# A change to a kernel

A Trainium2 kernel in raw Bass. Each change is traced through the code before it is run; then its result is given, and at the end why.

## The inputs

From the reference program:

~~~python
D_MODEL = 1024
BATCH = 1
SEQ = 256
DEPTH = 2
N_HEADS = 16
HEAD_DIM = D_MODEL // N_HEADS
MOBA_BLOCK = 256
MOBA_TOPK = 3
Q_CHUNK = 32
ROPE_THETA = 10000.0
RWKV_HEAD = 64
RWKV_HEADS = D_MODEL // RWKV_HEAD
DECAY_LORA = 64
AAA_LORA = 64
GATE_LORA = 128
LNX_EPS = 64e-5
D_FF = ((8 * D_MODEL // 3 + 127) // 128) * 128
CONV_WIDTH = 3
N_MIXERS = 2
N_ATTN_LAYERS = (DEPTH + N_MIXERS - 1) // N_MIXERS
N_RWKV_LAYERS = DEPTH // N_MIXERS
RMS_EPS = 1e-6
_first_inputs = first_inputs
_narrow_inputs = first_inputs
CHUNK = 64
Q_BLOCK = 128
MEM_LEN = 256
ROPE_THETA_2 = 500000.0
LN_EPS = 1e-5
DEEPNORM_ALPHA = (2.0 * DEPTH) ** 0.25
DEEPNORM_BETA = (8.0 * DEPTH) ** -0.25
DIFF_HEADS = 8
DIFF_HEAD_DIM = 64
DIFF_ROPE_DIM = DIFF_HEAD_DIM // 4
MLA_HEADS = 8
MLA_Q_RANK = 256
MLA_KV_RANK = 256
MLA_ROPE_DIM = 32
MLA_NOPE_DIM = 96
MLA_V_DIM = 128
IDX_HEADS = 16
IDX_DIM = 64
IDX_ROPE_DIM = IDX_DIM // 4
IDX_TOPK_MAX = 256
MEM_HEADS = 4
N_GROUPS = 4
EXPERTS_PER_GROUP = 4
def setup_inputs(seed=0):
    out = dict(first_inputs(seed))
    for name, value in second_inputs(seed + 1).items():
        if name != "x":
            out[name + "_2"] = value
    return out
def setup_inputs(seed=0):
    import zlib
    import numpy as np
    out = dict(_drawn_inputs(seed))
    spreads = {}
    factors = {'a_lambda_2': 8.0,
     'a_subln_g_2': 8.0,
     'b_q_norm_g_2': 8.0,
     'b_kv_norm_g_2': 8.0,
     'moe_b_group_2': 8.0,
     'moe_b_expert_2': 8.0}
    for name, (base, spread) in spreads.items():
        noise = np.random.default_rng([zlib.crc32(name.encode()), seed]).standard_normal(out[name].shape)
        drawn = base * np.exp(spread * noise) if base else spread * noise
        out[name] = jnp.asarray(drawn.astype(out[name].dtype))
    for name, factor in factors.items():
        out[name] = (out[name] * factor).astype(out[name].dtype)
    return out
~~~

## The kernel

This version passes the check below. Parts that the changes do not touch are left out, as marked.

~~~python
import math
from collections import namedtuple
from contextlib import ExitStack, contextmanager
import numpy as np
import concourse.bass as bass
from concourse import mybir
F32 = mybir.dt.float32
F32R = mybir.dt.float32r
I32 = mybir.dt.int32
ALU = mybir.AluOpType
ACT = mybir.ActivationFunctionType
AX = mybir.AxisListType.X
P = 128
SEQ = 256
D = 1024
T = SEQ // P
# ... lines 17 to 19 left out
FT = F_FF // P
# ... lines 21 to 30 left out
NCH = SEQ // CHUNK
# ... lines 32 to 36 left out
MASKED = -1e30
TAKEN = -3e38
# ... lines 39 to 43 left out
BLK = 2048
# ... lines 45 to 57 left out
        self.sem, self.base, self.count = sem, 0, 0
    def up(self, step=1, runs=1):
        self.count += step * runs
        return self.sem
    def at(self, n):
        return self.base + n
def build_program(nc, d, out):
    with ExitStack() as ctx:
        def sb(name, shape, dt=F32):
            return ctx.enter_context(nc.sbuf_tensor(name, shape, dt))
        ring = sb("ring", [P, SLOTS, UNIT])
        h = sb("h", [P, T, D])
        xT = sb("xT", [P, KD, SEQ])
        rows = sb("rows", [P, 2, D])
        ident = sb("ident", [P, P])
        cols = sb("cols", [P, N_COLS])
        mask = sb("mask", [P, T, SEQ])
# ... lines 75 to 77 left out
        stat = sb("stat", [P, 128])
# ... lines 79 to 84 left out
        def open_part():
            space = ExitStack()
            n = len(PARTS[len(parts)])
            parts.append((space, space.enter_context(nc.sbuf_tensor(f"arena{len(parts)}_{opened[0]}", [P, n, BLK], F32))))
# ... lines 89 to 101 left out
        def bank(b):
            return ps[:, b, :]
        def blk(i):
            return span(i, i + 1)
        def fill(pe, n, b=7):
            wide = ident[:].rearrange("p (o f) -> p o f", o=1).broadcast_to([P, 2, P])
            for _ in range(n):
                pe.matmul(bank(b)[:, 0:2 * P].rearrange("p (o f) -> p o f", o=2), ident[:], wide, start=True, stop=True, skip_group_check=True)
# ... lines 110 to 116 left out
        def sig(name):
# ... lines 118 to 127 stand in the diff
            eng.wait_ge(s.sem, s.count)
# ... lines 129 to 163 left out
        def stream(block, n, ahead=None):
# ... lines 165 to 185 left out
        def row_stats(dve, t, c):
            return dve.bn_stats(bn[:, t, c, :], h[:, t, c * 512:(c + 1) * 512])
        def add_residual(dve, t, c, scale, product):
            x = h[:, t, c * 512:(c + 1) * 512]
            link(dve, "dve_step", dve.scalar_tensor_tensor(x, x, scale, product, ALU.mult, ALU.add))
            return row_stats(dve, t, c)
        def scale_rows_by_parts(dve):
            rows_in = sig("rows_loaded")
            for bias in unscaled:
                dve.wait_ge(rows_in.sem, rows_in.base)
                for t in range(T):
                    link(dve, "dve_step", dve.tensor_tensor(h[:, t, :], h[:, t, :], rows[:, 0, :], ALU.mult))
# ... lines 198 to 200 left out
                        link(dve, "dve_step", dve.tensor_tensor(h[:, t, :], h[:, t, :], rows[:, 1, :], ALU.add))
# ... lines 202 to 210 left out
        def mean_squares(dve, x, first):
            if first:
                for t in range(T):
                    dve.wait_ge(sig(f"x_loaded{t}").sem, 16)
                    for c in range(2):
                        ins = row_stats(dve, t, c)
                link(dve, "dve_step", ins)
            for t in range(T):
                ins = dve.bn_aggr(mv[:, t, :], bn[:, t, :, :])
            link(dve, "dve_step", ins)
            ms_ready = sig("mean_square")
# ... lines 222 to 224 left out
                link(dve, "dve_step", dve.tensor_tensor(ms, mean, mean, ALU.mult))
# ... lines 226 to 259 left out
        def norm_pe(pe, norm, place, after):
            ready, tp = [sig("normed_dve"), sig("normed_act")], sig("transposed")
            for f in range(2):
                for t in range(T):
                    if norm.kind != "rows":
                        pe.wait_ge(ready[t].sem, ready[t].at(f + 1))
                    for k in range(4 * f, 4 * f + 4):
                        ins = pe.transpose(place(k)[:, t * P:(t + 1) * P], norm.src[:, t, k * P:(k + 1) * P], ident[:])
                        if t == T - 1 and k in after:
                            ins.then_inc(tp.up(after[k]), after[k])
        def split_place(k):
            return bank(2 + k)[:, 0:SEQ] if k < 6 else bank(k)[:, SEQ:2 * SEQ]
        SPLIT_AFTER = {0: 1, 1: 1, 2: 1, 3: 1, 7: 4}
# ... lines 273 to 276 left out
        def from_rows(x, scale=None):
# ... lines 278 to 305 left out
        def split_norm(kind, gain, bias=None, z=None, first=False):
            if kind == "ln":
                unscaled.append(bias is not None)
            return Norm(kind, gain, bias, z if kind == "rms" else h, first)
        def norm(kind, gain, bias=None, z=None):
            norm = Norm(kind, gain, bias, z if kind == "rms" else h, False)
# ... lines 312 to 341 stand in the diff
            with new_block() as block:
                ms_ready, root, inv_ready, rows_in, done = sig("mean_square"), sig("row_root"), sig("inverse_ready"), sig("rows_loaded"), sig("rows_done")
# ... lines 344 to 349 left out
                def _(dve):
# ... lines 351 to 360 left out
                    for f, c in enumerate(row_halves()):
                        dve.wait_ge(centred.sem, centred.at(f + 2))
                        dve.scalar_tensor_tensor(h[:, 1, c], h[:, 1, c], rstd[:, 1:2], rows[:, 1, c], ALU.mult, ALU.add).then_inc(done.up(), 1)
                @block.sync
                def _(sp):
                    stored = sig("stored")
                    for n, (t, c) in enumerate([(0, slice(0, D))] + [(1, c) for c in row_halves()]):
# ... lines 368 to 385 stand in the diff
                def evacuate(e):
                    def body(eng):
                        for n, (s, o, t, f) in enumerate(jobs):
# ... lines 389 to 395 stand in the diff
                            else:
                                ins = eng.tensor_copy(q, i) if scale is None else eng.tensor_scalar(q, i, scale, None, ALU.mult)
                            ins.then_inc(free[e].up(), 1)
# ... lines 399 to 404 stand in the diff
            a = tmp[:, 0:heads * rot].rearrange("p (a f) -> p a f", a=heads)
# ... lines 406 to 410 left out
            link(dve, "dve_step", dve.tensor_tensor(b[:, :, half:rot], v[:, :, 0:half], wide(sin[:, half:rot]), ALU.mult))
# ... lines 412 to 422 left out
        def split_operands(bufs, width):
            close_part()
            with ExitStack() as space:
                opened[0] += 1
                yield [[space.enter_context(nc.sbuf_tensor(f"{name}_{x}{opened[0]}", shape, F32R))[:] for x in "hl"]
                       for name, shape in (("x", [P, KD, SEQ]), ("w", [P, bufs, width]))]
            open_part()
        BUFS = 4
        EVAC_AT = BUFS - 1
        def split_projection(block, j0, units, src, xs, ws, act_evac, dve_evac, act_first=None, act_between=None, dve_between=None, norm=None):
            x_high, x_split, high, split, used = (sig(x) for x in ("x_high", "x_split", "weights_high", "weights_split", "chunk_used"))
# ... lines 434 to 441 left out
            def _(act):
                def split_weights(q):
# ... lines 444 to 448 left out
                    if q >= BUFS:
                        act.wait_ge(used.sem, used.at(q - BUFS + 1))
# ... lines 451 to 456 stand in the diff
                        norm_act(act, norm)
# ... lines 458 to 474 left out
            def _(dve):
# ... lines 476 to 483 left out
                for q in range(n):
# ... lines 485 to 493 left out
                    if dve_between is not None:
                        dve_between(dve, q)
# ... lines 496 to 501 stand in the diff
                pe.wait_ge(x_split.sem, x_split.at(q + 1))
            elif q < KD and q % 2 == 0:
                pe.wait_ge(x_split.sem, x_split.at(q // 2 + 1))
            pe.wait_ge(split.sem, split.at(q + 1))
        def project(units, dest=None, src=None, rotary=None, residual=None, row_src=(), loads_due=None, norm=None, act_aside=None, dve_aside=None):
            src = xT if src is None else src
            j0 = next_unit(units)
            with split_operands(BUFS, COLS) as (xs, ws), new_block() as block:
                used, evac, tail = sig("chunk_used"), sig("act_evacuated"), sig("rows_finished")
# ... lines 511 to 524 stand in the diff
                    apart = KD * units - (BUFS if residual is not None else 0)
                    for q in range(apart):
                        u, k = q // KD, q % KD
                        chunk_ready(pe, q, norm)
                        if u >= 2 and k == 0:
                            pe.wait_ge(evac.sem, evac.at(T * (u - 1)))
                        for t in range(T):
                            last = rows_of(q, t)
                        last.then_inc(used.up(), 1)
                    if residual is not None:
                        for t in range(T):
                            for q in range(apart, KD * units):
                                if t == 0:
                                    chunk_ready(pe, q, norm)
# ... lines 539 to 545 stand in the diff
                    if residual is not None and u == units - 1:
                        load_root(act)
                    if residual is None:
                        act.wait_ge(used.sem, used.at(KD * (u + 1)))
                        for t in range(T):
                            act.copy(dest(u, t), bank(T * (u % 2) + t)).then_inc(evac.up(), 1)
                def dve_evac(dve, u, t):
                    if residual is not None:
                        if u < units - 1:
                            dve.wait_ge(used.sem, used.at(KD * (u + 1)))
                        else:
                            dve.wait_ge(tail.sem, tail.at(t + 1))
                        add_residual(dve, t, u, residual, bank(T * (u % 2) + t))
                    elif rotary is not None and rotary(u) is not None:
                        heads, dh, at, rot, cos, sin, tmp = rotary(u)
                        if j0 == 0 and u == 0:
# ... lines 562 to 569 stand in the diff
                    pe.wait_ge(free.sem, free.at(n + m // 2 - 3))
                for k in range(KD):
                    last = pe.matmul(bank((n + m // 2) % 4)[:, (m % 2) * SEQ:(m % 2 + 1) * SEQ], w[:, k, m * P:(m + 1) * P],
# ... lines 573 to 576 left out
        def project_features(src, dst, units=2, act_aside=None, dve_aside=None, norm=None):
            j0 = next_unit(units)
            with split_operands(BUFS, COLS) as (xs, ws), new_block() as block:
# ... lines 580 to 593 stand in the diff
                        if u >= 2 and k == 0:
                            pe.wait_ge(evac.sem, evac.at(2 * (u - 1)))
# ... lines 596 to 598 left out
                        last.then_inc(used.up(), 1)
# ... lines 600 to 605 left out
                def on_the_side(dve, q):
# ... lines 607 to 616 left out
                    if q == KD * units - 1:
                        for x in asides:
                            for _ in x:
# ... lines 620 to 625 stand in the diff
            pT = work[1][:, 0:1024].rearrange("p (b c s) -> p b c s", b=2, c=4)
            nmax, sums, rs = (stat[:, a:a + 8].rearrange("p (b t) -> p b t", b=4) for a in (0, 8, 16))
            width = (P if masked else SEQ, SEQ)
# ... lines 629 to 633 left out
            with new_block() as block:
                s_mm, p_mm, o_mm = sig("scores_ready"), sig("transposed"), sig("product_ready")
                s_out, m_ready, p_ready = sig("scores_copied"), sig("max_ready"), sig("probs_ready")
# ... lines 637 to 643 stand in the diff
                                pe.wait_ge(s_out.sem, s_out.at(T * (i + group - ns)))
# ... lines 645 to 659 left out
                        if i >= MIX:
                            m = i - MIX
                            pe.wait_ge(pT_ready.sem, pT_ready.at(m + 1))
                            if m >= 2:
                                pe.wait_ge(o_out.sem, o_out.at(m - 1))
                            for c, (t, kt) in enumerate(tiles):
                                last = pe.matmul(bank(o_bank[m % 2])[:, t * dv:(t + 1) * dv], pT[:, m % 2, c, :], v(m, kt), start=(kt == 0), stop=(kt == width[t] // P - 1))
                            last.then_inc(o_mm.up(), 1)
                @block.vector
                def _(dve):
                    if masked:
                        dve.wait_ge(mask_in.sem, mask_in.count)
                    for i in range(maps + MIX):
                        if i < maps:
                            b = i % 4
# ... lines 675 to 694 left out
                                link(dve, "dve_step", dve.tensor_scalar(rs[:, b, :], rs[:, b, :], nlam[:], None, ALU.mult))
# ... lines 696 to 706 left out
                def _(act):
                    for i in range(maps + TURN):
                        if i >= TURN:
# ... lines 710 to 714 left out
                            act.copy(pT[:, m % 2, 0:n, :], bank(p_bank[m % 2])[:, 0:total].rearrange("p (c s) -> p c s", c=n)).then_inc(pT_ready.up(), 1)
                        if i < maps:
                            b = i % 4
                            if i >= 4:
                                act.wait_ge(o_out.sem, o_out.at(i - 3))
                            for t in range(T):
                                max_out = s_out if masked else m_ready
# ... lines 722 to 727 stand in the diff
        with new_block() as block:
# ... lines 729 to 734 left out
# ... lines 735 to 740 stand in the diff
            for o, i in [(cos0[:], d["cos0"]), (sin0[:], d["sin0"])]:
                sp.dma_start(o, i).then_inc(rotary_in.up(16), 16)
            sp.dma_start(mask[:], d["causal"]).then_inc(mask_in.up(16), 16)
# ... lines 744 to 814 left out
        def ffn_stage(n_units, layer, norm, row_src=(), ahead=()):
# ... lines 816 to 819 left out
            with ExitStack() as space:
                def parts_of(name, shape):
                    return [space.enter_context(nc.sbuf_tensor(f"{name}_{x}{layer}", shape, F32R))[:] for x in "hl"]
# ... lines 823 to 838 left out
                with new_block() as block:
                    x_ready, high, split, used = (sig(x) for x in ("x_split", "weights_high", "weights_split", "chunk_used"))
                    biased, conv_ready, act_ready, hid_made, hid_high, hid_ready = (sig(x) for x in ("gate_biased", "conv_ready", "gate_active", "hidden_made", "hidden_high", "hidden_ready"))
                    rows_in, ahead_in, summed = sig("rows_loaded"), sig("ahead_loaded"), sig("rows_finished")
                    def wait_used(eng, u, c):
# ... lines 844 to 850 stand in the diff
# ... lines 851 to 879 left out
                    def _(act):
                        def split_chunk(u, c):
# ... lines 882 to 884 left out
# ... lines 885 to 890 stand in the diff
                            norm_x_act(act, norm, xs, k)
                        for n, r in enumerate(row_src):
                            act.dma_start(rows[:, n, :], r.rearrange("(o f) -> o f", o=1).broadcast_to([P, D])).then_inc(rows_in.up(16), 16)
                        for u in range(n_units + 1):
                            b = u % 2
                            if u < n_units:
# ... lines 897 to 906 left out
                                for f in range(2):
                                    ft = 2 * u + f
                                    act.activation(conv[:, b, f, :], g[:, f, :], ACT.Identity, bias=col("conv_b", layer * FT + ft),
                                                   scale=col("conv_w", (layer * 3 + 2) * FT + ft)).then_inc(biased.up(), 1)
# ... lines 911 to 923 left out
                    def _(dve):
# ... lines 925 to 958 left out
                        for t in range(T):
                            for c in range(2):
# ... lines 961 to 966 stand in the diff
# ... lines 967 to 975 left out
        def rwkv():
# ... lines 977 to 1010 left out
            with new_block() as block:
                mix_ready, mm, evac = [sig(f"mix_ready_{x}") for x in "wagkrv"], sig("product_ready"), sig("act_evacuated")
# ... lines 1013 to 1017 left out
                @block.vector
# ... lines 1019 to 1024 stand in the diff
                        if x == "v":
                            dve.wait_ge(mm.sem, mm.at(A_HID + 1))
                        for k in range(KD):
                            dve.scalar_tensor_tensor(mixes[x][:, k, :], xx[:, k, :], col("mu", mu_of[x] * KD + k), xT[:, k, :], ALU.mult, ALU.add).then_inc(mix_ready[n].up(), 1)
                    dve.wait_ge(mix_ready[5].sem, mix_ready[5].at(KD))
                    dve.wait_ge(c_in.sem, c_in.at(64))
                    dve.wait_ge(evac.sem, evac.at(W_OUT + 4))
# ... lines 1032 to 1090 left out
                    def up(n, wo, hid):
                        for f in range(4):
                            pe.wait_ge(evac.sem, evac.at(n + f - 3))
                            for m in range(2):
                                c = (2 * f + m) * P
                                last = pe.matmul(bank((n + f) % 4)[:, m * SEQ:(m + 1) * SEQ], wo[:, c:c + P], hid, start=True, stop=True)
                            last.then_inc(mm.up(), 1)
# ... lines 1098 to 1225 left out
            def pairs(q):
# ... lines 1227 to 1232 left out
            def nt_out(q):
# ... lines 1234 to 1240 stand in the diff
                                         "state_ready", "state_updated", "y_copied", "z_ready", "z_turned", "z_gated", "masks_made")}
                out_done = sig("rows_finished")
                powers_ready, powers_copied, x_ready, x_added = ([sig(x + str(q)) for q in range(2)] for x in ("powers_ready", "powers_copied", "x_ready", "x_added"))
                def wait(eng, name, count):
                    eng.wait_ge(n[name].sem, n[name].at(count))
# ... lines 1246 to 1438 left out
                def _(dve):
# ... lines 1440 to 1526 left out
                        dve.wait_ge(sig("row_root").sem, sig("row_root").at(c + 1))
# ... lines 1528 to 1532 left out
                    for t in range(T):
                        for u in range(2):
                            dve.wait_ge(out_done.sem, out_done.at(T * t + u + 1))
# ... lines 1536 to 1539 left out
                def _(sp):
# ... lines 1541 to 1546 stand in the diff
        def final_norm_act(act, q):
            if q == 1:
                ms_ready, root = sig("mean_square"), sig("row_root")
# ... lines 1550 to 1565 left out
        def differential():
# ... lines 1567 to 1575 left out
            with new_block() as block:
                sq, ms, root = sig("squares_ready"), sig("mean_square"), sig("row_root")
# ... lines 1578 to 1586 stand in the diff
                @block.vector
                def _(dve):
                    dve.wait_ge(sq.sem, sq.at(1))
                    link(dve, "dve_step", dve.tensor_reduce(stat[:, 0:16], blk(2).rearrange("p (a f) -> p a f", f=P), AX, ALU.add))
                    dve.tensor_scalar(stat[:, 0:16], stat[:, 0:16], 1.0 / P, LN_EPS, ALU.mult, ALU.add).then_inc(ms.up(), 1)
                    link(dve, "dve_step", dve.tensor_scalar(stat[:, 48:49], col("subln", 0), 1.0 - LAMBDA_INIT, None, ALU.mult))
# ... lines 1593 to 1598 stand in the diff
            o = tok(3)
# ... lines 1600 to 1603 left out
        def mixture(layer, gain, shift, store=None):
            row_src = (d["ln_g"][3 * layer + 2], d["ln_b"][3 * layer + 2])
# ... lines 1606 to 1650 left out
            with new_block() as block:
# ... lines 1652 to 1672 left out
                def at(i, u):
                    return i * EPG + u
# ... lines 1675 to 1684 left out
                def scale(dve):
# ... lines 1686 to 1688 left out
                def load_rows(act):
                    act.wait_ge(scaled.sem, scaled.at(1))
                    for n, r in enumerate(row_src):
                        act.dma_start(rows[:, n, :], r.rearrange("(o f) -> o f", o=1).broadcast_to([P, D])).then_inc(rows_in.up(16), 16)
                def gate_up_weights(j):
                    return ring[:, j % SLOTS, 0:DOWN_AT].rearrange("p (g k n) -> p g k n", g=2, k=KD)
                def down_weights(j):
# ... lines 1696 to 1702 stand in the diff
                        pe.wait_ge(copied.sem, copied.at(count))
                        for t in range(T):
                            last = pe.matmul(bank(4)[:, t * ROUTE:(t + 1) * ROUTE], xT[:, k, t * P:(t + 1) * P], col("route", (layer * KD + k) * ROUTE, ROUTE),
# ... lines 1706 to 1912 left out
                def _(dve):
# ... lines 1914 to 2022 left out
                    for n, (t, c) in enumerate(QUARTERS):
                        dve.wait_ge(summed.sem, summed.at(n + 1))
# ... lines 2025 to 2028 left out
# ... lines 2029 to 2034 stand in the diff
                    for n in range(SLOTS, EU + 1):
# ... lines 2036 to 2038 left out
                        if n > SLOTS:
                            sp.wait_ge(dn.sem, dn.at(n - SLOTS))
# ... lines 2041 to 2046 stand in the diff
            if store is None:
# ... lines 2048 to 2050 left out
        def sparse_mla():
            cin = blk(2)[:, 0:T * 640].rearrange("p (t f) -> p t f", t=T)
            kpad = blk(3)[:, 1024:2048].rearrange("p (t a f) -> p t a f", t=T, a=4)
            cT = blk(4)[:, 0:1024].rearrange("p (k s) -> p k s", k=4)
            kiT = blk(4)[:, 1024:1280]
            q_tok, qi_tok, v_tok = tok(5), tok(6), tok(7)
            qT, kT, qiT = fm(8), fm(9), xT
            j0 = next_unit(1)
            with new_block() as block:
                mm, ev, dv = sig("product_ready"), sig("act_evacuated"), sig("dve_evacuated")
                sq, ms, root, ready, tp = sig("row_stats"), sig("mean_square"), sig("row_root"), sig("normed"), sig("transposed")
                ss = stat[:, 0:4].rearrange("p (t a) -> p t a", t=T)
# ... lines 2063 to 2068 stand in the diff
                        for c in range(2):
                            for k in range(KD):
                                last = pe.matmul(bank(2 * t + c)[:, 0:B_IN // 2], xT[:, k, t * P:(t + 1) * P], w[:, k, halves[c]:halves[c + 1]], start=(k == 0), stop=(k == KD - 1))
# ... lines 2072 to 2084 left out
                def _(act):
                    for t in range(T):
                        for c in range(2):
                            act.wait_ge(mm.sem, mm.at(2 * t + c + 1))
                            act.copy(cin[:, t, halves[c]:halves[c + 1]], bank(2 * t + c)[:, 0:B_IN // 2]).then_inc(ev.up(), 1)
                    act.wait_ge(ev.sem, ev.at(4))
# ... lines 2091 to 2094 left out
                    act.activation(stat[:, 8:12], stat[:, 4:8], ACT.Sqrt).then_inc(root.up(), 1)
# ... lines 2096 to 2102 stand in the diff
                        link(dve, "dve_step", ins)
# ... lines 2104 to 2125 left out
                    for t in range(T):
# ... lines 2127 to 2147 stand in the diff
                                n += 1
# ... lines 2149 to 2188 left out
                def _(dve):
                    scale_rows(dve)
                    tmp = blk(4)[:, 1280:2048]
                    for t in range(T):
                        dve.wait_ge(ev.sem, ev.at(4))
                        link(dve, "dve_step", rope(dve, q_tok[:, t, :], 8, P, MLA_NOPE, MLA_ROPE, cosr[:, t, :], sinr[:, t, :], tmp))
# ... lines 2195 to 2201 stand in the diff
            with new_block() as block:
                mm, ev, summed = sig("product_ready"), sig("act_evacuated"), [sig("early_scores_summed"), sig("late_scores_summed")]
                found = [sig("early_keys_found"), sig("late_keys_found")]
# ... lines 2205 to 2210 stand in the diff
                            pe.wait_ge(ev.sem, ev.at(i - 3))
                        for t, (lo, hi) in enumerate(SUM):
# ... lines 2213 to 2224 left out
                def _(dve):
# ... lines 2226 to 2239 left out
                    for _ in range(TOPK // 8):
                        for t, (lo, hi) in enumerate(SUM):
                            dve.max(top8[:, t, :], left[:, lo:hi]).then_inc(found[t].up(), 1)
                        for t, (lo, hi) in enumerate(SUM):
                            dve.wait_ge(found[t].sem, found[t].count)
                            dve.match_replace(left[:, lo:hi], top8[:, t, :], left[:, lo:hi], TAKEN).then_inc(found[t].up(), 1)
                        for t in range(T):
# ... lines 2247 to 2252 stand in the diff
        first_attention()
# ... lines 2254 to 2262 left out
        mixture(0, *ln_cols(1))
# ... lines 2264 to 2269 stand in the diff
def _ffn_units(gate, up, down):
# ... lines 2271 to 2293 left out
    before, upto = (s_ < t_).astype(f), (s_ <= t_).astype(f)
# ... lines 2295 to 2342 left out
~~~

## The check

Each version is built for the chip and then run in the instruction-level simulator with its race detector on. The run must end, and the outputs must be finite and agree with the reference within bounds. A version can fail by a data race, a semaphore race, a deadlock, NaN or inf, wrong values, a read of memory that it has not written, or a refusal by the build. The simulator fills memory that was never written with NaN and refuses most reads of bytes that still belong to an earlier tile. The race detector takes semaphore waits and drains, with what follows from them, as order. Queue order serves between TensorE's matmuls and transposes, except in the row-tile case below; on another engine it does not order a compute instruction's write after an earlier compute instruction's read, whatever the distance. It also counts as data races, when nothing orders them, two engines on one PSUM bank and 32-partition quadrant, reads included; two matmuls from different row tiles of one tiling mode into one bank and quadrant; and two Pool instructions in which different Q7 cores both read or both write the same 16 partitions, the cores being counted from each operand's start partition. A wait on an engine's compute instruction covers its earlier compute instructions. Most reads of SBUF or PSUM bytes last written under another tensor's name are refused, padding included.

## Change 1, to the kernel above

~~~diff
--- before.py
+++ after.py
@@ -118,10 +118,20 @@
             if name not in signals:
                 signals[name] = Signal(ctx.enter_context(nc.semaphore(name)))
             return signals[name]
-        def new_block():
+        end, running, open_block = {}, [], ExitStack()
+        @contextmanager
+        def new_block(apart=False):
             for s in signals.values():
                 s.base = s.count
-            return nc.Block(no_gpsimd_drain=True)
+            if apart or not running:
+                close_block()
+                running.append(open_block.enter_context(nc.Block(no_gpsimd_drain=True)))
+            yield running[0]
+        def close_block():
+            open_block.close()
+            running.clear()
+        def until(s, n=None):
+            return s.sem, s.count if n is None else s.at(n)
         def link(eng, name, ins, step=1):
             s = sig(name)
             ins.then_inc(s.up(step), step)
@@ -312,30 +322,32 @@
             def place(k):
                 return bank(k // 2)[:, (k % 2) * SEQ:(k % 2 + 1) * SEQ]
             with new_block() as block:
-                tp = sig("transposed")
+                tp, from_act, from_dve = sig("transposed"), sig("x_from_act"), sig("x_from_dve")
                 @block.scalar
                 def _(act):
                     norm_act(act, norm)
                     for k in (0, 1, 4, 5):
                         act.wait_ge(tp.sem, tp.at((k | 1) + 1))
                         if bias is None:
-                            act.activation(xT[:, k, :], place(k), ACT.Copy, scale=gain[:, k:k + 1])
+                            act.activation(xT[:, k, :], place(k), ACT.Copy, scale=gain[:, k:k + 1]).then_inc(from_act.up(), 1)
                         else:
-                            act.activation(xT[:, k, :], place(k), ACT.Identity, bias=bias[:, k:k + 1], scale=gain[:, k:k + 1])
+                            act.activation(xT[:, k, :], place(k), ACT.Identity, bias=bias[:, k:k + 1], scale=gain[:, k:k + 1]).then_inc(from_act.up(), 1)
                 @block.vector
                 def _(dve):
                     norm_dve(dve, norm)
                     for k in (2, 3, 6, 7):
                         dve.wait_ge(tp.sem, tp.at((k | 1) + 1))
                         if bias is None:
-                            dve.tensor_scalar(xT[:, k, :], place(k), gain[:, k:k + 1], None, ALU.mult)
+                            ins = dve.tensor_scalar(xT[:, k, :], place(k), gain[:, k:k + 1], None, ALU.mult)
                         else:
-                            dve.tensor_scalar(xT[:, k, :], place(k), gain[:, k:k + 1], bias[:, k:k + 1], ALU.mult, ALU.add)
+                            ins = dve.tensor_scalar(xT[:, k, :], place(k), gain[:, k:k + 1], bias[:, k:k + 1], ALU.mult, ALU.add)
+                        ins.then_inc(from_dve.up(), 1)
                 @block.tensor
                 def _(pe):
-                    fill(pe, 3)
+                    fill(pe, 3, end["bank"])
                     norm_pe(pe, norm, place, {1: 2, 3: 2, 5: 2, 7: 2})
                     fill(pe, 4)
+            end.update(act=until(from_act), dve=until(from_dve))
             if kind != "rms":
                 unscaled.append(bias is not None)
         def norm_out(store):
@@ -368,18 +380,19 @@
                         sp.wait_ge(done.sem, done.at(n + 1))
                         sp.dma_start(store[t * P:(t + 1) * P, c], h[:, t, c]).then_inc(stored.up(16), 16)
                     sp.wait_ge(stored.sem, stored.at(16 * 3))
-        def transpose_all(pairs, scale=None):
+        def transpose_all(pairs, scale=None, late=False):
             with new_block() as block:
                 tp, free = sig("transposed"), [sig("act_evacuated"), sig("dve_evacuated")]
-                jobs = [(s, o, t, f) for s, o in pairs for t in range(T) for f in range(2)]
+                jobs = [(s, o, t, f) for f in range(2) for s, o in pairs for t in range(T)]
                 @block.tensor
                 def _(pe):
+                    pe.wait_ge(*end["turned"])
                     for n, (s, o, t, f) in enumerate(jobs):
-                        if n >= 8:
-                            pe.wait_ge(free[n % 2].sem, free[n % 2].at(n // 2 - 3))
+                        if n == (0 if late else 4):
+                            pe.wait_ge(*end["act"])
                         for k in range(4):
                             c = (4 * f + k) * P
-                            last = pe.transpose(bank(n % 8)[:, k * P:(k + 1) * P], s[:, t, c:c + P], ident[:])
+                            last = pe.transpose(bank((n + 4) % 8)[:, k * P:(k + 1) * P], s[:, t, c:c + P], ident[:])
                         last.then_inc(tp.up(), 1)
                     if len(jobs) < 8:
                         fill(pe, 3)
@@ -389,7 +402,7 @@
                             if n % 2 != e:
                                 continue
                             eng.wait_ge(tp.sem, tp.at(n + 1))
-                            i = bank(n % 8).rearrange("p (k s) -> p k s", k=4)
+                            i = bank((n + 4) % 8).rearrange("p (k s) -> p k s", k=4)
                             q = o[:, 4 * f:4 * f + 4, t * P:(t + 1) * P]
                             if e == 0:
                                 ins = eng.copy(q, i) if scale is None else eng.activation(q, i, ACT.Copy, scale=scale)
@@ -399,6 +412,7 @@
                     return body
                 block.scalar(evacuate(0))
                 block.vector(evacuate(1))
+            end.update(pe=until(tp), act=until(free[0]), dve=until(free[1]))
         def rope(dve, x, heads, dh, at, rot, cos, sin, tmp):
             half = rot // 2
             v = x.rearrange("p (a f) -> p a f", a=heads)[:, :, at:at + rot]
@@ -451,6 +465,8 @@
                     split_act(act, ws[0][:, q % BUFS, :], source(q), high)
                 if act_first is not None:
                     act_first(act)
+                if "pe" in end:
+                    act.wait_ge(*end["pe"])
                 if norm is not None:
                     if norm.first:
                         load_root(act)
@@ -496,6 +512,15 @@
                     evacuate(lambda u, k: dve_evac(dve, u, k // 2) if k in (0, 2) else None, q)
                 for t in range(T):
                     dve_evac(dve, units - 1, t)
+        def open_rows(pe, norm):
+            if norm.kind == "rows":
+                for x in ("rows", "act", "dve"):
+                    pe.wait_ge(*end[x])
+                norm_pe(pe, norm, split_place, SPLIT_AFTER)
+            else:
+                fill(pe, 3, end["bank"])
+                norm_pe(pe, norm, split_place, SPLIT_AFTER)
+                fill(pe, 2, 0)
         def chunk_ready(pe, q, norm):
             x_split, split = sig("x_split"), sig("weights_split")
             if norm is not None and q < KD:
@@ -511,14 +536,7 @@
                 rows_in = sig("rows_loaded")
                 @block.tensor
                 def _(pe):
-                    if norm is None:
-                        fill(pe, 5)
-                    elif norm.kind == "rows":
-                        norm_pe(pe, norm, split_place, SPLIT_AFTER)
-                    else:
-                        fill(pe, 3, 0)
-                        norm_pe(pe, norm, split_place, SPLIT_AFTER)
-                        fill(pe, 2, 0)
+                    open_rows(pe, norm)
                     def rows_of(q, t):
                         u, k = q // KD, q % KD
                         return three(pe, bank(T * (u % 2) + t), [x[:, k, t * P:(t + 1) * P] for x in xs], [w[:, q % BUFS, :] for w in ws], k == 0, k == KD - 1)
@@ -539,7 +557,10 @@
                                 last = rows_of(q, t)
                             last.then_inc(tail.up(), 1)
                         fill(pe, 4)
+                rows_free = end.get("dve")
                 def load_rows(sp):
+                    if row_src:
+                        sp.wait_ge(*rows_free)
                     for i, r in enumerate(row_src):
                         sp.dma_start(rows[:, i, :], r.rearrange("(o f) -> o f", o=1).broadcast_to([P, D])).then_inc(rows_in.up(16), 16)
                 def act_evac(act, u):
@@ -562,8 +583,13 @@
                             dve.wait_ge(sig("rotary_loaded").sem, 32)
                         dve.wait_ge(evac.sem, evac.at(T * u + t + 1))
                         link(dve, "dve_step", rope(dve, dest(u, t), heads, dh, at, rot, cos[:, t, :], sin[:, t, :], tmp))
+                        end["turned"] = until(sig("dve_step"))
                 split_projection(block, j0, units, src, xs, ws, act_evac, dve_evac, act_between=act_aside, dve_between=dve_aside, norm=norm)
                 stream(block, units if loads_due is None else loads_due, first_loads if j0 == 0 else load_rows)
+            if residual is None:
+                end.update(pe=until(used), act=until(evac), dve=until(sig("weights_split")), rows=until(sig("weights_split")))
+            else:
+                end.update(pe=until(tail), dve=until(sig("dve_step")), bank=7)
         def project_fm(pe, w, src, n, out_bank, free):
             for m in range(4):
                 if m % 2 == 0 and n + m // 2 >= 4:
@@ -580,14 +606,7 @@
                 used, evac = sig("chunk_used"), sig("act_evacuated")
                 @block.tensor
                 def _(pe):
-                    if norm is None:
-                        fill(pe, 5)
-                    elif norm.kind == "rows":
-                        norm_pe(pe, norm, split_place, SPLIT_AFTER)
-                    else:
-                        fill(pe, 3, 0)
-                        norm_pe(pe, norm, split_place, SPLIT_AFTER)
-                        fill(pe, 2, 0)
+                    open_rows(pe, norm)
                     for q in range(KD * units):
                         u, k = q // KD, q % KD
                         chunk_ready(pe, q, norm)
@@ -620,6 +639,7 @@
                                 pass
                 split_projection(block, j0, units, src, xs, ws, act_evac, lambda dve, u, t: None, act_between=act_aside, dve_between=on_the_side, norm=norm)
                 stream(block, units)
+            end.update(pe=until(used), act=until(evac), dve=until(sig("weights_split")), rows=until(sig("weights_split")))
         def attention(maps, q, k, v, dv, o, scale, masked, work, diff=False, halves=False):
             TURN, MIX = 2, 3
             s_sb = work[0].rearrange("p (b s) -> p b s", b=4)
@@ -637,7 +657,8 @@
                 pT_ready, o_out = sig("act_evacuated"), sig("dve_evacuated")
                 @block.tensor
                 def _(pe):
-                    fill(pe, 4)
+                    for x in ("act", "dve"):
+                        pe.wait_ge(*end[x])
                     for i in range(maps + MIX):
                         if i < maps and i % group == 0:
                             if i >= ns:
@@ -722,6 +743,8 @@
                                 act.wait_ge(max_out.sem, max_out.at(T * i + t + 1))
                                 x = s_sb[:, b, at[t]:at[t] + width[t]]
                                 act.activation(x, x, ACT.Exp, bias=nmax[:, b, t:t + 1], scale=-1.0 if masked else 1.0, accum_out=sums[:, b, t:t + 1]).then_inc(p_ready.up(), 1)
+            end.update(pe=until(o_mm), act=until(pT_ready), dve=until(o_out), rows=until(o_out))
+        end["bank"] = 0
         mask_in, x_in, ident_in, cols_in = sig("mask_loaded"), [sig(f"x_loaded{t}") for t in range(T)], sig("identity_loaded"), sig("columns_loaded")
         rotary_in, chunks_in = sig("rotary_loaded"), sig("first_chunks_loaded")
         pos["issued"] = SLOTS
@@ -735,6 +758,7 @@
             def _(act):
                 act.dma_start(ident[:], d["ident"]).then_inc(ident_in.up(16), 16)
                 act.dma_start(ring[:, 0, 0:2 * COLS], loads[0][:, 0:2 * COLS]).then_inc(chunks_in.up(16), 16)
+        close_block()
         def first_loads(sp):
             sp.dma_start(cols[:], d["cols"]).then_inc(cols_in.up(16), 16)
             sp.dma_start(ring[:, 0, 2 * COLS:KD * COLS], loads[0][:, 2 * COLS:KD * COLS]).then_inc(loaded[0].up(16), 16)
@@ -844,7 +868,7 @@
                         eng.wait_ge(used.sem, used.at(number[u, c] + 1))
                     @block.tensor
                     def _(pe):
-                        fill(pe, 3, 0)
+                        fill(pe, 3, end["bank"])
                         norm_pe(pe, norm, split_place, SPLIT_AFTER)
                         fill(pe, 4, 0)
                         def quarter(u, c, t, n):
@@ -885,6 +909,7 @@
                             if q >= bufs:
                                 act.wait_ge(used.sem, used.at(q - bufs + 1))
                             split_act(act, chunk(0, u, c), source(u, c), high)
+                        act.wait_ge(*end["pe"])
                         split_chunk(0, 0)
                         norm_act(act, norm)
                         for k in range(KD):
@@ -961,6 +986,9 @@
                                 dve.wait_ge(summed.sem, summed.at(2 * t + c + 1))
                                 add_residual(dve, t, c, 1.0, bank(4 + 2 * t + c))
                     stream(block, n_units)
+                end.update(pe=until(summed), dve=until(sig("dve_step")), bank=0)
+                if ahead:
+                    end.update(rows=until(ahead_in), act=until(sig("hidden_high")))
             open_part()
             open_part()
         def first_attention():
@@ -1019,6 +1047,7 @@
                 def _(dve):
                     def step(ins):
                         link(dve, "dve_step", ins)
+                    dve.wait_ge(*end["act"])
                     link(dve, "dve_step", dve.tensor_tensor(xx[:, :, 1:SEQ], xT[:, :, 0:SEQ - 1], xT[:, :, 1:SEQ], ALU.subtract))
                     link(dve, "dve_step", dve.tensor_scalar(xx[:, :, 0:1], xT[:, :, 0:1], -1.0, None, ALU.mult))
                     for n, x in enumerate("wagkrv"):
@@ -1234,7 +1263,7 @@
                 return bank(NT_BANK + q).rearrange("p (m w s) -> p m w s", m=GROUP, w=2)
             def x_out(q):
                 return bank(X_BANK + q)[:, 0:GROUP * 64].rearrange("p (m s) -> p m s", m=GROUP)
-            with new_block() as block:
+            with new_block(apart=True) as block:
                 c_in = sig("small_loaded")
                 n = {x: sig(x) for x in ("bk_turned", "bk_copied", "g_ready", "g_masked", "m_ready", "an_begun", "x_begun",
                                          "values_done", "rhs_ready", "rhs_copied0", "rhs_copied1", "u_ready", "u_copied", "y_ready",
@@ -1541,6 +1570,7 @@
                     wait(sp, "u_ready", NCH)
                     for j in range(first, first + 3):
                         load(sp, j)
+            end.update(pe=until(out_done), dve=until(sig("dve_step")), bank=6)
         memK, memV = fm(0), tok(1)
         def ln_cols(i):
             return col("ln_g", i * KD, KD), col("ln_b", i * KD, KD)
@@ -1578,9 +1608,10 @@
                 o3 = blk(5).rearrange("p (a f) -> p a f", f=P)
                 @block.tensor
                 def _(pe):
-                    fill(pe, 14)
+                    fill(pe, 14, 3)
                 @block.scalar
                 def _(act):
+                    act.wait_ge(*end["dve"])
                     act.activation(blk(2), blk(5), ACT.Square).then_inc(sq.up(), 1)
                     act.wait_ge(ms.sem, ms.at(1))
                     act.activation(stat[:, 16:32], stat[:, 0:16], ACT.Sqrt).then_inc(root.up(), 1)
@@ -1593,6 +1624,7 @@
                     dve.wait_ge(root.sem, root.at(1))
                     link(dve, "dve_step", dve.reciprocal(stat[:, 32:48], stat[:, 16:32]))
                     link(dve, "dve_step", dve.tensor_tensor(o3, o3, stat[:, 32:48].rearrange("p (a o) -> p a o", o=1).broadcast_to([P, 16, P]), ALU.mult))
+            end.update(dve=until(sig("dve_step")), rows=until(sig("dve_step")), act=until(sig("row_root")))
             project(2, residual=ALPHA, row_src=(d["ln_g"][0], d["ln_b"][0]), norm=from_rows(o, stat[:, 48:49]))
         def cross_attention(layer):
             project_features(xT, fm(2), norm=split_norm("ln", *ln_cols(3 * layer)))
@@ -1696,7 +1728,7 @@
                     return ring[:, j % SLOTS, DOWN_AT:UNIT].rearrange("p (f n) -> p f n", f=2)
                 @block.tensor
                 def _(pe):
-                    fill(pe, 3)
+                    fill(pe, 3, end["bank"])
                     norm_pe(pe, own_norm, turned_rows, {1: 2, 3: 2, 5: 2, 7: 2})
                     for n, (k, copied, count) in enumerate([(0, from_act, 1), (2, from_dve, 1), (1, from_act, 2), (3, from_dve, 2),
                                                             (4, from_act, 3), (6, from_dve, 3), (5, from_act, 4), (7, from_dve, 4)]):
@@ -2029,6 +2061,7 @@
                 pos["issued"] = last_load
                 @block.sync
                 def _(sp):
+                    sp.wait_ge(*end["pe"])
                     sp.dma_start(bias, d["route_b"][layer].rearrange("(o f) -> o f", o=1).broadcast_to([P, ROUTE])).then_inc(got.up(16), 16)
                     sp.dma_start(w[:, 512:512 + 2 * P + SLOTS_E], d["slots"]).then_inc(got.up(16), 16)
                     sp.dma_start(rank, d["rank"].rearrange("(o f) -> o f", o=1).broadcast_to([P, 4])).then_inc(got.up(16), 16)
@@ -2041,6 +2074,7 @@
                             load_down(sp, j0 + n - 1)
                     for j in range(j0 + EU, last_load):
                         load(sp, j)
+            end.update(pe=until(summed), dve=until(sig("dve_step")), bank=0)
             space.close()
             open_part()
             open_part()
@@ -2063,6 +2097,8 @@
                 halves = (0, B_IN // 2, B_IN)
                 @block.tensor
                 def _(pe):
+                    for x in ("act", "dve"):
+                        pe.wait_ge(*end[x])
                     arrived(pe, j0)
                     w = ring[:, j0 % SLOTS, 0:KD * B_IN].rearrange("p (k n) -> p k n", k=KD)
                     for t in range(T):
@@ -2096,7 +2132,7 @@
                     act.wait_ge(tp.sem, tp.at(T + 1))
                     for hd in range(KD):
                         act.copy(kT[96:128, hd, :], bank(6)[96:128, 0:SEQ])
-                    act.copy(kiT, bank(6)[:, SEQ:2 * SEQ])
+                    act.copy(kiT, bank(6)[:, SEQ:2 * SEQ]).then_inc(ev.up(), 1)
                 @block.vector
                 def _(dve):
                     def step(ins):
@@ -2127,21 +2163,23 @@
                         dve.wait_ge(tp.sem, tp.at(t + 1))
                         for a, g in enumerate(("q_norm", "kv_norm")):
                             g3 = col(g, 0, 2).rearrange("p (k o) -> p k o", o=1).broadcast_to([P, 2, P])
-                            dve.tensor_tensor(cT[:, 2 * a:2 * a + 2, t * P:(t + 1) * P], bank(4 + t)[:, a * 256:(a + 1) * 256].rearrange("p (k s) -> p k s", k=2), g3, ALU.mult)
+                            dve.tensor_tensor(cT[:, 2 * a:2 * a + 2, t * P:(t + 1) * P], bank(4 + t)[:, a * 256:(a + 1) * 256].rearrange("p (k s) -> p k s", k=2), g3, ALU.mult).then_inc(dv.up(), 1)
                 stream(block, 1)
+            end.update(act=until(ev), dve=until(dv))
             j0 = next_unit(2)
             with new_block() as block:
                 mm, ev = sig("product_ready"), sig("act_evacuated")
                 @block.tensor
                 def _(pe):
                     n = 0
+                    pe.wait_ge(*end["dve"])
                     arrived(pe, j0)
                     w = ring[:, j0 % SLOTS, 0:4096].rearrange("p (a k n) -> p a k n", a=2, k=2)
                     for a in range(2):
                         for c in range(2):
                             for t in range(T):
-                                if n >= 8:
-                                    pe.wait_ge(ev.sem, ev.at(n - 7))
+                                if n == 6:
+                                    pe.wait_ge(*end["act"])
                                 for k in range(2):
                                     last = pe.matmul(bank(n % 8), cT[:, k, t * P:(t + 1) * P], w[:, a, k, c * 512:(c + 1) * 512], start=(k == 0), stop=(k == 1))
                                 last.then_inc(mm.up(), 1)
@@ -2195,7 +2233,8 @@
                     for t in range(T):
                         dve.wait_ge(ev.sem, ev.at(8))
                         link(dve, "dve_step", rope(dve, qi_tok[:, t, :], 16, IDX_DIM, 0, DIFF_ROPE, cosd[:, t, :], sind[:, t, :], tmp))
-            transpose_all([(q_tok, qT), (qi_tok, qiT)])
+            end.update(act=until(ev), turned=until(sig("dve_step")))
+            transpose_all([(q_tok, qT), (qi_tok, qiT)], late=True)
             score, left = blk(5)[:, 0:512], blk(5)[:, 512:1024]
             relus = blk(6).rearrange("p (b s) -> p b s", b=4)
             top8 = stat[:, 0:16].rearrange("p (t n) -> p t n", t=T)
@@ -2205,6 +2244,8 @@
                 SUM = ((0, P), (P, P + SEQ))
                 @block.tensor
                 def _(pe):
+                    for x in ("act", "dve"):
+                        pe.wait_ge(*end[x])
                     for i in range(IDX_HEADS):
                         hs = slice(64 * (i % 2), 64 * (i % 2) + 64)
                         if i >= 4:
@@ -2247,6 +2288,7 @@
                             dve.wait_ge(found[t].sem, found[t].count)
                     for t, (lo, hi) in enumerate(SUM):
                         dve.tensor_scalar(mask[:, t, 0:hi - lo], left[:, lo:hi], TAKEN / 2, MASKED, ALU.is_gt, ALU.mult)
+            end.update(act=until(ev))
             attention(KD, lambda m, t: [qT[:, m, t * P:(t + 1) * P]], lambda m: [kT[:, m, :]], lambda m, kt: v_tok[:, kt, m * P:(m + 1) * P], P,
                       lambda m, t: tok(5)[:, t, m * P:(m + 1) * P], (MLA_ROPE + MLA_NOPE) ** -0.5, True, (blk(2), blk(3)))
             project(2, residual=ALPHA, row_src=(d["ln_g"][3], d["ln_b"][3]), norm=from_rows(tok(5)))
@@ -2264,6 +2306,7 @@
         sparse_mla()
         cross_attention(1)
         mixture(1, *ln_cols(4), store=out)
+        close_block()
 def _units(w, width):
     k, n = w.shape
     return w.reshape(k // P, P, n // width, width).transpose(2, 1, 0, 3).reshape(n // width, P, k // P * width)
~~~

### Trace

1. The diff, hunk by hunk.
 - `new_block`: one Block is shared by consecutive stages unless `apart=True`; `base = count` still runs per stage. It adds `close_block`, `until`, and the dict `end`.
 - `norm`: increments `x_from_act`, `x_from_dve` on the xT writes; the fill bank becomes `end["bank"]`.
 - `transpose_all`: job order by f, banks `(n + 4) % 8`, waits on `end["turned"]` and `end["act"]`; stores pe, act, dve.
 - `split_projection`: act waits on `end["pe"]`. `open_rows`: for "rows" PE waits on rows, act, dve.
 - `project`, `project_features`: `load_rows` waits on the old `end["dve"]`; ends recorded.
 - `attention`: PE waits on act and dve instead of fill; ends recorded. `end["bank"] = 0`, `close_block()` after the setup block.
 - `ffn_stage`: act waits on `end["pe"]`. rwkv: dve waits on `end["act"]`; the chunk loop is `apart`.
 - `differential`: fill bank 3, act waits on `end["dve"]`. `mixture`: fill bank, sp waits on `end["pe"]`.
 - `sparse_mla`: waits before PE, new increments on the `kiT` copy and the cT products, `n == 6` wait, `late=True`, `end.update(act=until(ev))` after the key search.
 - Final `close_block()`.

2. What is removed. Each stage formerly ended its own Block, which separated every engine's compute of one stage from the next. After the change only `apart=True` and the two `close_block()` calls separate stages. So every dependency across stages needs a semaphore wait, also between two instructions of one engine. The Trainium skill's VectorE page says the pipeline DRAIN does not make a same-engine read-after-write safe, and the kernel's many `link(dve, "dve_step", ...)` calls follow that.

3. Counts in `until`. `until(s)` stores `s.count`, taken after the stage's increments were traced; `until(ev)` in the score block is after all of that stage's act increments. Signals keep absolute counts and `at(n)` adds the base. `transposed` is raised by PE, `act_evacuated` by act, `dve_evacuated` by dve. No wait on them can be met by a foreign increment among the printed lines.

4. `transpose_all` banks. Does n=0 write a bank still being read? Jobs for the two MLA pairs: 2 f × 2 pairs × 2 t = 8, n=0..7 on banks 4,5,6,7,0,1,2,3, each used once, so dropping `n >= 8` is sound for 8 jobs. With `late=True`, n=0 waits on `end["act"]`, all of the preceding evacuations. `end["turned"]` is the dve_step count after the ropes, and dve's earlier work is covered. That closes.

5. fill and `norm_pe` after a residual project. `end["bank"]=7`: bank 7 was last read as the split_place(7) source, and PE itself waited for `x_split` before the matmuls, so a fill there is ordered. `split_place(0)` is bank 2, read by `add_residual` at u=1, t=0. PE waits on `ready[t]`, produced after `mean_squares`, whose `link` waits follow every row_stats. Ordered. `fill(pe, 2, 0)` comes later still.

6. Rows buffer. `load_rows` overwrites `rows`; who reads it last? Scale steps on dve. `rows_free = end.get("dve")` is a dve count from the preceding stage, and a wait on an engine's compute instruction covers its earlier compute instructions. The first project has an empty `row_src`, so the None is not unpacked. Closed.

7. sparse_mla, first two blocks. cT: each product does `.then_inc(dv.up(), 1)`, and PE of the second block waits on `end["dve"]=until(dv)` before reading cT. kiT: the act copy increments ev, and `end["act"]` carries it. At n=6 PE waits on it before writing bank 6, which the kT and kiT copies read; n=0..5 use banks 0..5, where banks 4 and 5 were read by dve (covered by `end["dve"]`) and 0..3 by act's cin copies, which the transposes depended on. Closed.

8. The key search and the masked attention. In the search, `top8` and `left` are guarded by `found[t]`. The block ends:
 `dve.tensor_scalar(mask[:, t, 0:hi - lo], left[:, lo:hi], TAKEN / 2, MASKED, ALU.is_gt, ALU.mult)`
 for t=0 (columns 0..127) and t=1 (0..255). It has no `then_inc` and no `link`. Next comes `end.update(act=until(ev))`, which leaves `end["dve"]` at the dve evacuations of `transpose_all`, before the search. Then `attention(..., True, ...)` runs in the same Block.

9. Is the mask write ordered before attention's mask read? Attention's dve begins `dve.wait_ge(mask_in.sem, mask_in.count)`, the semaphore of the setup DMA, long since at its count. For i=0 the scores come from PE, which waited on `end["act"]` (act's relu evacuations) and `end["dve"]` (the transpose evacuations). Act's relus precede the final search rounds and depend on nothing after them. So the chain PE → dve at i=0 holds no completion of the mask write. No increment exists on it, so no wait can cover it until a later dve increment is waited on. The masked read itself is in omitted lines 675-694; `masked` with the mask wait at the head and `max_out = s_out if masked` place it at the score copy, before any later dve result is awaited.

10. Could an intervening instruction give order? The printed lines between are two mask writes, `end.update`, then the attention's dve head. None is a drain or a wait on the writes. For t=1 the write is the instruction immediately in front of attention's dve work, so the silicon hazard is real too. Formerly the Block boundary stood there.

11. Remaining places. `stat` reuse: the search's `top8` is stat 0..15 and act writes `sums` at 8..15 after waiting on `s_out` from dve, which covers the earlier dve reads. `differential`: act waits on `end["dve"]` before squaring blk(5), and dve writes stat after `sq`. `mixture`: sp waits on `end["pe"]`, the tail of the residual project, which follows the earlier readers. These close on the printed lines.

12. Weighing. Values may well come out right in a simulator that runs dve in order, but the mask write in step 8 and its read in attention have nothing between them that the detector counts as order, on every schedule. No cyclic wait and no shape fault was met earlier. The forecast is a data race on `mask` between VectorE instructions of the key search and of the masked attention.

Verdict before the run: it fails with a data race (chance of passing: 10 in 100).

### Result

The version failed with a data race.

~~~text
RaceCondition: Single-core race (core 0)
READ(stat) without proper synchronization with prior op WRITE(stat) which is DVE instruction #247, but this READ is only synchronized with DVE instructions through #246.
Prior Instruction I-1607 : DVE BNStats wait:S[dve_step]>=39 out=[dt.float32@stat_set+26:[[128, 128], [1, 6]]] in=[dt.float32@h_set+1536:[[2048, 128], [1, 512]]] 
Current Instruction I-3335 : DVE BNStatsAggregate out=[dt.float32@stat_set+34:[[128, 128], [1, 2]]] in=[dt.float32@stat_set+20:[[128, 128], [1, 12]]]  update:S[dve_step]++1
~~~

## Trying a fix

The message: DVE `bn_stats` #247 writes `stat` from column 26, reading `h` at 1536, so t=1, c=1. The later `bn_aggr` reads columns 20 to 31, ordered only through #246. In `add_residual` the `link` follows the addition (hence `dve_step` >= 39), and the returned `row_stats` carries no increment. `mean_squares` links statistics only if `first`. Step 5 wrongly gave every `row_stats` a later link: t=1's addition covers t=0's statistics, nothing covers t=1's. Sharing the Block in `new_block` removed the boundary. The first `bn_aggr` needs its own link; waiting for it covers #247 for every residual stage. Same slip: the search's `mask` writes (steps 8 and 9), and, likely, `rwkv`, whose DVE awaits ACT's `xT` writes but not its own.

~~~diff
--- before.py
+++ after.py
@@ -227,6 +227,5 @@
                 link(dve, "dve_step", ins)
             for t in range(T):
-                ins = dve.bn_aggr(mv[:, t, :], bn[:, t, :, :])
-            link(dve, "dve_step", ins)
+                link(dve, "dve_step", dve.bn_aggr(mv[:, t, :], bn[:, t, :, :]))
             ms_ready = sig("mean_square")
             if x == "ln":
@@ -1049,4 +1048,5 @@
                         link(dve, "dve_step", ins)
                     dve.wait_ge(*end["act"])
+                    dve.wait_ge(*end["dve"])
                     link(dve, "dve_step", dve.tensor_tensor(xx[:, :, 1:SEQ], xT[:, :, 0:SEQ - 1], xT[:, :, 1:SEQ], ALU.subtract))
                     link(dve, "dve_step", dve.tensor_scalar(xx[:, :, 0:1], xT[:, :, 0:1], -1.0, None, ALU.mult))
@@ -2288,5 +2288,5 @@
                             dve.wait_ge(found[t].sem, found[t].count)
                     for t, (lo, hi) in enumerate(SUM):
-                        dve.tensor_scalar(mask[:, t, 0:hi - lo], left[:, lo:hi], TAKEN / 2, MASKED, ALU.is_gt, ALU.mult)
+                        link(dve, "dve_step", dve.tensor_scalar(mask[:, t, 0:hi - lo], left[:, lo:hi], TAKEN / 2, MASKED, ALU.is_gt, ALU.mult))
             end.update(act=until(ev))
             attention(KD, lambda m, t: [qT[:, m, t * P:(t + 1) * P]], lambda m: [kT[:, m, :]], lambda m, kt: v_tok[:, kt, m * P:(m + 1) * P], P,
~~~

The t=0 aggregate reads statistics already covered by t=1's addition; its completion then orders #247 before the t=1 aggregate. The mask links order both mask writes, and their reads of `left`, before attention's DVE work. The added `rwkv` wait names a count that an earlier stage raises, so it cannot close a cycle. Extra `dve_step` increments are counted by `link`. The main risk is another missing cross-stage order in left-out lines, hidden by this first report. Chance of passing: 60 in 100.

The patched version passed the check.

The pass bears out the cause, though the patched version was not run on a chip. "Step 5 wrongly gave every `row_stats` a later link" is too strong: the `link` after the loop is later, but follows the read. "Nothing covers t=1's" is too broad as well: the message has the read ordered through #246, so of t=1's statistics only #247 lacks cover. The patch cures the fault. The `mask` links and `rwkv` wait, both resting on left-out lines, are not proven singly; `QUARTERS`, which the "every residual stage" claim needs, is unprinted.

## Why change 1 failed

Deciding rule, from the message and the check: on an engine other than TensorE, queue position alone orders no read after an earlier write. Each stage's own `nc.Block` end had separated the two.

On a chip the outcome is unclear. The Trainium skill's VectorE page says DRAIN does not protect such a read, but measured that one intervening DVE op removed stale reads; the t=0 `bn_aggr` stands between. BNStats was not measured.

The trace in hindsight. The forecast of a data race was right, but it named `mask`, while the message names `stat`. Step 2 held the right principle, except that the check takes queue order between TensorE instructions as order, save across row tiles.

Step 5's "`mean_squares`, whose `link` waits follow every row_stats" is true as far as it goes: the `link` after the `bn_aggr` loop is unconditional, and its wait covers the earlier DVE work for PE. The step did not ask what stands before `bn_aggr`. Step 11 goes through `stat` reuse as a remaining place and leaves this read out.

The `mask` suspicion of steps 8 to 10 was not tested alone: the failing run stopped at `stat`, and the patched version links the `mask` writes as well. Step 9 rested on left-out lines for the read. Step 10's "so the silicon hazard is real too" is unsupported: which DVE instructions stand between the t=1 write and its read is left out.

To carry over. When Block ends between stages are removed, list for each engine its last reads and writes that no wait covers, and check that every conflicting access in a later stage waits for them, on the same engine too unless it is TensorE with its queue order. Read every conditional `link` for the case in which it is skipped.
